# A change to a kernel

A Trainium2 kernel in Tile. Each change is traced through the code before it is run; then its result is given, and at the end why.

## The inputs

From the reference program:

~~~python
D_MODEL = 1024
BATCH = 1
SEQ = 2048
DEPTH = 2
DEC_BATCH = 8
DEC_SEQ = 8
PAST_LEN = 16384
PAGE_SIZE = 128
N_MIXERS = 2
N_LAYERS_A = (DEPTH + N_MIXERS - 1) // N_MIXERS
N_LAYERS_B = DEPTH // N_MIXERS
A_HEADS = 8
A_DK = 128
A_DV = 128
A_QK = A_HEADS * A_DK
A_VW = A_HEADS * A_DV
A_CONV_CH = 2 * A_QK + A_VW
CONV_W = 4
A_PROJ = A_CONV_CH + A_VW + 2 * A_HEADS
B_HEADS = 4
B_DK = 256
B_DV = 512
B_QK = B_HEADS * B_DK
B_VW = B_HEADS * B_DV
B_PROJ = 2 * B_QK + 2 * B_VW
CHUNK = 64
ROPE_BASE = 10000.0
EPS = 1e-6
F32 = jnp.float32
kernel_name = 'hybrid_gdn_retention_step'
_drawn_inputs = setup_inputs
def setup_inputs(seed: int = 0) -> dict:
    key = jax.random.key(seed)
    ks = jax.random.split(key, 16)
    nrm = jax.random.normal
    dt = jnp.exp(jax.random.uniform(ks[8], (N_LAYERS_A, A_HEADS), F32,
                                    math.log(1e-3), math.log(1e-1)))
    return {
        'x_prompt': nrm(ks[0], (BATCH, SEQ, D_MODEL), F32),
        'x_sample': nrm(ks[1], (DEC_BATCH, DEC_SEQ, D_MODEL), F32),
        'state_gdn_ssm': 0.1 * nrm(ks[2], (N_LAYERS_A, DEC_BATCH, A_HEADS, A_DK, A_DV), F32),
        'state_gdn_conv': nrm(ks[3], (N_LAYERS_A, DEC_BATCH, CONV_W - 1, A_CONV_CH), F32),
        'state_ret': 0.1 * nrm(ks[4], (N_LAYERS_B, DEC_BATCH, B_HEADS, B_DK, B_DV), F32),
        'norm_w': 1.0 + 0.02 * nrm(ks[5], (DEPTH, D_MODEL), F32),
        'w_in_a': nrm(ks[6], (N_LAYERS_A, D_MODEL, A_PROJ), F32) * D_MODEL ** -0.5,
        'conv_w_a': nrm(ks[7], (N_LAYERS_A, CONV_W, A_CONV_CH), F32) * CONV_W ** -0.5,
        'a_log_a': jnp.log(jax.random.uniform(ks[9], (N_LAYERS_A, A_HEADS), F32, 1.0, 16.0)),
        'dt_bias_a': dt + jnp.log(-jnp.expm1(-dt)),
        'onorm_a': 1.0 + 0.02 * nrm(ks[10], (N_LAYERS_A, A_DV), F32),
        'w_out_a': nrm(ks[11], (N_LAYERS_A, A_VW, D_MODEL), F32) * A_VW ** -0.5,
        'w_in_b': nrm(ks[12], (N_LAYERS_B, D_MODEL, B_PROJ), F32) * D_MODEL ** -0.5,
        'onorm_b': 1.0 + 0.02 * nrm(ks[13], (N_LAYERS_B, B_HEADS, B_DV), F32),
        'w_out_b': nrm(ks[14], (N_LAYERS_B, B_VW, D_MODEL), F32) * B_VW ** -0.5,
        'final_norm_w': 1.0 + 0.02 * nrm(ks[15], (D_MODEL,), F32),
    }
def setup_inputs(seed=0):
    import zlib
    import numpy as np
    out = dict(_drawn_inputs(seed))
    spreads = {}
    factors = {'onorm_a': 3.314, 'onorm_b': 6.04, 'final_norm_w': 2.848}
    for name, (base, spread) in spreads.items():
        noise = np.random.default_rng([zlib.crc32(name.encode()), seed]).standard_normal(out[name].shape)
        drawn = base * np.exp(spread * noise) if base else spread * noise
        out[name] = __import__('jax').numpy.asarray(drawn.astype(out[name].dtype))
    for name, factor in factors.items():
        out[name] = (out[name] * factor).astype(out[name].dtype)
    return out
~~~

## The kernel

This version passes the check below. Parts that the changes do not touch are left out, as marked.

~~~python
import math
from contextlib import ExitStack
import numpy as np
import concourse.bass as bass
import concourse.tile as tile
from concourse import mybir
from concourse._compat import with_exitstack
F32 = mybir.dt.float32
F32R = mybir.dt.float32r
AF = mybir.ActivationFunctionType
ALU = mybir.AluOpType
SEQ = 2048
D = 1024
NS = 64
AH = 8
BH = 4
EPS = 1e-6
TB = 512
PAST = 16384.0
_OUTS = lambda S: [
    ("yT", (D, S + NS)),
    ("ssm_p", (AH, 128, 128)),
# ... lines 23 to 28 left out
class _Pipe:
    def __init__(self, tc):
        self.tc = tc
        self.t = 0.0
        self.tasks = []
    def add(self, gen, prio, deps=(), lat=0.0, hp=0):
        k = _Task(gen, prio, [d for d in deps if d is not None and not d.done], self.t + lat, hp)
        self.tasks.append(k)
        return k
    def _runnable(self):
        return [k for k in self.tasks if all(d.done for d in k.deps)]
    def _step(self, k):
        try:
            if k.hp:
                with self.tc.high_priority(offset=k.hp):
                    k.ready = self.t + next(k.gen)
            else:
                k.ready = self.t + next(k.gen)
        except StopIteration:
            k.done = True
            self.tasks.remove(k)
    def pump(self):
        while True:
            c = [k for k in self._runnable() if k.ready <= self.t]
            if not c:
                return
            self._step(min(c, key=lambda k: (k.prio, k.ready)))
    def wait(self, *ks):
        for k in ks:
            while k is not None and not k.done:
                self.pump()
                if not k.done:
                    self.t = max(self.t, min(x.ready for x in self._runnable()))
    def drain(self):
        while self.tasks:
            self.wait(self.tasks[0])
class _Task:
    def __init__(self, gen, prio, deps, ready, hp):
        self.gen, self.prio, self.deps, self.ready, self.hp, self.done = gen, prio, deps, ready, hp, False
@with_exitstack
def tile_hybrid(ctx: ExitStack, tc: tile.TileContext, a: dict, S: int):
    nc = tc.nc
    V, ACT, PL = nc.vector, nc.scalar, nc.gpsimd
    NB = S // TB
    SBO = 2
    XC = TB + NS
    pipe = _Pipe(tc)
    def mm(out, lhsT, rhs, start=True, stop=True):
        ins = nc.tensor.matmul(out, lhsT, rhs, start=start, stop=stop)
        n = rhs.free_size()
        pipe.t += (max(0.4167 * n, 107.0) if rhs.dtype == F32R else max(1.667 * n, 110.0)) / 1000.0
        if PIN:
            tc.keep_in_program_order(ins)
        return ins
    def tr(out, x):
        p = x.shape[0]
        ins = nc.tensor.transpose(out, x, ident[:p, :p])
        pipe.t += 0.11
        if PIN:
            tc.keep_in_program_order(ins)
    cst = ctx.enter_context(tc.tile_pool(name="cst", bufs=1))
    sb = ctx.enter_context(tc.tile_pool(name="sb", bufs=1))
    dr = ctx.enter_context(tc.tile_pool(name="dr", bufs=1, space=bass.MemoryType.DRAM))
    ab = ctx.enter_context(tc.tile_pool(name="ab", bufs=1))
    ps = ctx.enter_context(tc.tile_pool(name="ps", bufs=1, space=bass.MemoryType.PSUM))
    def pp(name):
        return ps.tile([128, 512], F32, tag="pp", bufs=3, name=name)
    def pf(name):
        return ps.tile([128, 512], F32, tag="f", bufs=2, name=name)
    def pc(name):
        return ps.tile([128, 512], F32, tag="c", bufs=1, name=name)
    def po(name):
        return ps.tile([128, 512], F32, tag="o", bufs=2, name=name)
    def until(task):
        while task is not None and not task.done:
            yield 0.3
    v3 = lambda t, b: t.rearrange("p (a b) -> p a b", b=b)
    blk = lambda t: t.rearrange("p (g s) -> p g s", s=32)[:, :, 0:8]
    oct_ = lambda t: t.rearrange("p (g s) -> p g s", s=8)
    x1p_d = dr.tile([D, S + NS], F32, name="x1p_d")
    x1_d = dr.tile([D, S + NS], F32, name="x1_d")
    def const(name, shape, src, pool=cst):
        t = pool.tile(list(shape), F32, name=name)
        nc.sync.dma_start(t, src)
        return t
    mhalf = cst.tile([128, 8], F32, name="mhalf")
    phalf = cst.tile([128, 8], F32, name="phalf")
    PL.memset(mhalf, -0.5)
    ACT.activation(phalf, mhalf, AF.Copy, scale=-1.0)
    pre0 = []
    for k in range(2):
        t = ab.tile([128, 4, XC], F32, tag=f"OG{k}", name=f"x0{k}")
        for j in range(4):
            rows = slice((4 * k + j) * 128, (4 * k + j + 1) * 128)
            nc.sync.dma_start(t[:, j, :TB], a["xT"][rows, :TB])
            if j == 0:
                nc.sync.dma_start(t[:, :, TB:], a["xT"][512 * k : 512 * (k + 1), S : S + NS].rearrange("(j p) t -> p j t", p=128))
            pre0.append(t[:, j, :])
            if k == 0 and j == 0:
                ones = const("ones", (128, 128), a["masks"][:, 1, :])
    ident = const("ident", (128, 128), a["masks"][:, 0, :])
    nw = const("nw", (128, 2, 8), a["norm_w"])
    ssB = cst.tile([128, NB, 4], F32, name="ssB")
    ssBs = cst.tile([64, 1], F32, name="ssBs")
    wn, xn_ = [0, 2], [0, 3]
    def xst(name):
        k = xn_[0] % xn_[1]
        xn_[0] += 1
        return (pa if k == 3 else sb).tile([128, XC], F32, tag=f"xst{k}", name=name)
    def wtile():
        k = wn[0] % wn[1]
        wn[0] += 1
        return (pa if k == 2 else sb).tile([128, 2, 1024], F32R, tag=f"w{k}", name="w")
    def wload(src):
        raw = sb.tile([128, 1024], F32, tag="wraw", bufs=2, name="wraw")
        w = wtile()
        nc.sync.dma_start(raw, src)
        ACT.copy(w[:, 0, :], raw)
        V.tensor_tensor(w[:, 1, :], raw, w[:, 0, :].bitcast(F32), op=ALU.subtract)
        return w
    def wload_ba():
        raw = sb.tile([128, 1024], F32, tag="wraw", bufs=2, name="wraw")
        w = wtile()
        r3, w3 = v3(raw[:, :512], 64), v3(w[:, 0, :], 128)
        nc.sync.dma_start(raw[:, :512], a["w_ba"])
        ACT.copy(w3[:, :, :64], r3)
        V.tensor_tensor(w3[:, :, 64:], r3, w3[:, :, :64].bitcast(F32), op=ALU.subtract)
        return w
    def split(hi, lo, x):
        ACT.copy(hi, x)
        V.tensor_tensor(lo, x, hi.bitcast(F32), op=ALU.subtract)
    PASSES = ((0, 0), (0, 1), (1, 0))
    def passes(w, k, ba):
        if ba:
            c = 128 * k
            both, hi = (w[:, 0, c : c + 128], 0, 128), (w[:, 0, c : c + 64], 1, 64)
            return (both, hi) if k == 0 else (hi, both)
        return [(w[:, wl, k * 128 : (k + 1) * 128], xl, 128) for wl, xl in PASSES]
    def proj(wk, xk, nk, width, second=pp):
        ss = [(0, width)] if width <= 512 else [(0, width // 2), (width // 2, width)]
        pst = [pp("pp"), second("pp")][: len(ss)]
        for k in range(nk):
            for i, (wl, xl) in enumerate(PASSES):
                for (s, e), p in zip(ss, pst):
                    mm(p[:, : e - s], wk(k, wl), xk(k, xl)[:, s:e],
                       start=(k == 0 and i == 0), stop=(k == nk - 1 and i == 2))
            if k < nk - 1:
                pipe.pump()
        return [(p, s, e) for (s, e), p in zip(ss, pst)]
    def colproj2(ws, xk, width, ba=False):
        h = width // 2
        if width <= 512:
            pst = [[(pp("pp2"), 0, width)] for _ in ws]
        else:
            pst = [[(pp("pp2"), 0, h), (pp("pp2"), h, width)], [(pp("pp2"), 0, h), (po("pp2"), h, width)]]
        for k in range(8):
            for j, (w, out) in enumerate(zip(ws, pst)):
                ks = passes(w, k, ba and j == 0)
                for i, (wk, xl, m) in enumerate(ks):
                    for p, s, e in out:
                        mm(p[:m, : e - s], wk, xk(k, xl)[:, s:e],
# ... lines 190 to 192 left out
        return pst
    def colproj(src, xk, width, second=pp):
        w = wload(src)
        return proj(lambda k, wl: w[:, wl, k * 128 : (k + 1) * 128], xk, 8, width, second)
    def pieces(pst, lo, hi):
        out = []
        for p, s, e in pst:
            l, h = max(s, lo), min(e, hi)
            if l < h:
                out.append((p[:, l - s : h - s], l - lo, h - lo))
        return out
    def rstd_of(ms, out, rows, n):
        V.tensor_scalar(ms, ms, 1.0 / D, EPS, op0=ALU.mult, op1=ALU.add)
        PL.tensor_tensor(out, ms, mhalf[:rows, :n], op=ALU.pow)
    def bcast_rstd(r, rs, name):
        rb = sb.tile([128, XC], F32, tag="rb", name=name)
        p = pf("rbp")
        for c in range(4):
            tr(p[:, c * 128 : (c + 1) * 128], r[:, c : c + 1].to_broadcast([128, 128]))
        ACT.copy(rb[:, :TB], p)
        if rs is not None:
            p = pf("rbs")
            tr(p[:, :NS], rs.to_broadcast([64, 128]))
            ACT.copy(rb[:, TB:], p[:, :NS])
        return rb
    def build_xn(src, n, layer, rb, width, pre=None):
        xn = []
        for k in range(8):
            if pre is not None:
                xs = pre[k]
            else:
                xs = xst("xs")
                nc.sync.dma_start(xs[:, :TB], src[k * 128 : (k + 1) * 128, n * TB : (n + 1) * TB])
                if width > TB:
                    nc.sync.dma_start(xs[:, TB:], src[k * 128 : (k + 1) * 128, S : S + NS])
            t = sb.tile([128, XC], F32, tag="tmp", bufs=2, name="xt")
            V.scalar_tensor_tensor(t[:, :width], xs[:, :width], nw[:, layer, k : k + 1], rb[:, :width],
                                   op0=ALU.mult, op1=ALU.mult)
            if k % 2 == 0:
                xp = sb.tile([128, 2, 2, XC], F32R, tag=f"xn{k // 2}", name=f"xn{k // 2}")
# ... lines 233 to 235 left out
        return xn
    w0 = [wload_ba(), wload(a["w_in_a"][8])]
    fnw = const("fnw", (128, 8), a["fnw"])
    sa = ExitStack()
    pa = sa.enter_context(tc.tile_pool(name="pa", bufs=1))
    dA = ctx.enter_context(tc.tile_pool(name="dA", bufs=2, space=bass.MemoryType.DRAM))
# ... lines 242 to 246 left out
    slot = const("slot", (128, 5), a["slot"], pa)
# ... lines 248 to 254 left out
    tail = pa.tile([128, 24, 3], F32, name="tail")
    PL.memset(tail, 0.0)
    CS = dr.tile([24, 128, NS], F32, name="CS")
    ZS = pa.tile([128, AH, NS], F32, name="ZS")
    Sst = []
    for g in range(4):
        s = pa.tile([128, 2, 128], F32, name=f"Sst{g}")
        Sst.append(s)
    stA = [None, None]
    def stats_A(n, cs):
        if cs[0] == 0:
            stA[0] = sb.tile([128, 8], F32, tag="ss", bufs=2, name="ss")
            stA[1] = sb.tile([128, 8], F32, tag="rr", bufs=2, name="rr")
        ss, rr = stA
        for c in cs:
            xt = sb.tile([128, 1024], F32, tag="wraw", bufs=2, name="xnat")
            r0 = n * TB + c * 128
            nc.sync.dma_start(xt, a["x_nat"][r0 : r0 + 128, :])
            ACT.activation(xt, xt, AF.Square, accum_out=ss[:, c : c + 1])
        if cs[-1] == 3:
            rstd_of(ss[:, 0:4], rr[:, 0:4], 128, 4)
    def stats_0(pre):
        acc = sb.tile([128, XC], F32, tag="rb", name="acc0")
        for k in range(8):
            sqsum(acc, pre[k], k)
        p = pf("csum")
        ss = sb.tile([128, 8], F32, tag="ss", bufs=2, name="ss")
        rr = sb.tile([128, 8], F32, tag="rr", bufs=2, name="rr")
# ... lines 283 to 290 left out
    def gates(ba, nq, samp, out):
        N8 = nq * 8
        def sm(name, keep=False):
            tag = ("s_" if samp and keep else "g_") + name
            return pa.tile([128, 4, 8], F32, tag=tag, bufs=1 if samp or not keep else 2, name=name)[:, :nq, :]
# ... lines 296 to 301 left out
        gt = pa.tile([128, 4, 40], F32, tag="gt", name="gt")[:, :nq, :]
        ACT.copy(gt, gp[:, :nq, 64:104])
        V.tensor_tensor(gt, gt, gp[:, :nq, 0:40], op=ALU.add)
        bb, aa = gt[:, :, 0:8], gt[:, :, 32:40]
        beta, xa, ax, e, u = sm("beta", True), sm("xa"), sm("ax"), sm("e"), sm("u")
        lu, nd, g = sm("lu"), sm("nd"), sm("g")
        V.tensor_tensor(xa, aa, bc(dtb), op=ALU.add)
        V.scalar_tensor_tensor(ax, xa, -1.0, xa, op0=ALU.mult, op1=ALU.max)
        ACT.activation(e, ax, AF.Exp, scale=-1.0)
        V.tensor_scalar(u, e, 1.0, None, op0=ALU.add)
# ... lines 312 to 314 left out
        V.tensor_tensor(nd, nd, u, op=ALU.mult)
        V.tensor_tensor(lu, lu, nd, op=ALU.subtract)
        V.scalar_tensor_tensor(lu, xa, 0.0, lu, op0=ALU.max, op1=ALU.add)
        V.tensor_tensor(g, lu, bc(nega), op=ALU.mult)
        if samp:
            V.tensor_scalar(g, g, slot[:, 4:5], None, op0=ALU.mult)
        ACT.activation(beta, bb, AF.Exp, scale=-1.0)
        V.tensor_scalar(beta, beta, 1.0, None, op0=ALU.add)
# ... lines 323 to 339 left out
        gr = pa.tile([32, 128], F32, tag="gr", name="gr")
        V.tensor_copy(gr[:N8], gtp[:N8, :128])
        Gd = dA.tile([4, 8, 128], F32, tag="Gds" if samp else "Gd", name="Gd")
# ... lines 343 to 346 left out
    def front_k(x, gt, nq, hsl, samp):
        nh = hsl.stop - hsl.start
        QK = x.QK
        u8 = lambda t: v3(t, nh)
        Gb = ab.tile([128, 8, 128], F32, tag="gd", bufs=2, name="Gb")
        for q in range(nq):
            nc.sync.dma_start(Gb[:, q * nh : (q + 1) * nh, :], gt["Gd"][q, hsl].partition_broadcast(128))
        dec = ab.tile([128, 8, 128], F32, tag="gd", bufs=2, name="dec")
        x.Kd = Kd = pa.tile([128, 8, 128], F32, tag="Kd", bufs=2, name="Kd")
        n2 = pa.tile([128, 8], F32, tag="n2", bufs=2, name="n2")
# ... lines 357 to 365 left out
        V.tensor_scalar(n2, n2, EPS, None, op0=ALU.add)
        rc = pa.tile([128, 8], F32, tag="rc", bufs=2, name="rc")
        V.reciprocal(rc, n2)
        Bv = pa.tile([128, 8], F32, tag="Bv", bufs=2, name="Bv")
        V.tensor_tensor(u8(Bv), gt["beta"][:, :, hsl], u8(rc), op=ALU.mult)
        nk = pa.tile([128, 8], F32, tag="nk", bufs=2, name="nk")
        PL.tensor_tensor(nk, n2, phalf, op=ALU.pow)
        kds = pa.tile([128, 8], F32, tag="kds", bufs=2, name="kds")
        V.tensor_tensor(u8(kds), gt["ks"][:, :, hsl], u8(Bv), op=ALU.mult)
        X = ab.tile([128, 8, 128], F32, tag="X", bufs=2, name="X")
# ... lines 376 to 381 left out
        V.tensor_tensor(dec, dec, Bv.unsqueeze(2).to_broadcast([128, 8, 128]), op=ALU.mult)
# ... lines 383 to 390 left out
        if samp:
            x.el = pa.tile([128, 8, 4], F32, tag="el", name="el")
            V.tensor_copy(x.el.unsqueeze(3), Gb.rearrange("p u (g s) -> p u g s", s=32)[:, :, :, 7:8])
        x.X, x.dec, x.Gb, x.nk, x.kds = X, dec, Gb, nk, kds
    def front_x(x, samp):
        X = x.X
        sl = dA.tile([4, 8, 32, 32], F32, tag="sl", name="sl")
# ... lines 398 to 400 left out
        LP = ab.tile([128, 32, 32], F32, tag="LP", name="LP")
        VP = pa.tile([128, 32, 8], F32, tag="VP", name="VP")
# ... lines 403 to 406 left out
        for m in range(nst):
            n = nst - m
            ncol = m // 4 + 1
            tm = pa.tile([128, 256], F32, tag="tm", name="tm")
# ... lines 411 to 415 left out
        XP = v3(pa.tile([128, 256], F32, tag="tm", name="XP"), 32)
        ACT.copy(XP, VP.rearrange("p r c -> p c r"))
        sx = dA.tile([32, 8, 4, 32], F32, tag="sx", name="sx")
# ... lines 419 to 427 left out
        VD = pa.tile([128, 8, 64], F32, tag="VD", name="VD")
        PL.memset(VD[0:32, :, 32:64], 0.0)
        V.transpose(VD[0:32, :, 0:32], X[0:32, :, 0:32])
        V.transpose(VD[32:64, :, 32:64], X[32:64, :, 32:64])
# ... lines 432 to 461 left out
    def front_q(x):
        QK, dec, Gb, kds = x.QK, x.dec, x.Gb, x.kds
        Am = pa.tile([128, 8, 128], F32, tag="Am", name="Am")
        Kd = x.Kd
        eq = pa.tile([128, 8], F32, tag="eq", bufs=2, name="eq")
# ... lines 467 to 484 left out
    def front_v(x, VTq):
        vn = pa.tile([128, 8, 128], F32, tag="vn", name="vn")
# ... lines 487 to 498 left out
    def post(gen):
        posts.append(pipe.add(gen, 1, [posts[-1]]))
    def gdn_on(o, u0, x):
        ss = pa.tile([128, 2], F32, tag="oss", bufs=2, name="oss")
        on = pa.tile([128, 2, 128], F32, tag="on", bufs=2, name="on")
        for j in range(2):
            ACT.activation(on[:, j, :], o[:, j, :], AF.Square, scale=128.0 ** -0.5, accum_out=ss[:, j : j + 1])
        so = pa.tile([128, 2], F32, tag="so", bufs=2, name="so")
        PL.tensor_tensor(so, ss, x.eq[:, u0 : u0 + 2], op=ALU.add)
        PL.tensor_tensor(so, so, mhalf[:, :2], op=ALU.pow)
        V.tensor_tensor(on, o, so.unsqueeze(2).to_broadcast([128, 2, 128]), op=ALU.mult)
        return on
    def gdn_post(on, fin, z=None):
        yield LAT_O
        yield from until(z)
        oT = v3(pf("oT"), 128)
        for j in range(2):
            tr(oT[:, j, :], on[:, j, :])
        fin(oT)
    def chain(n, g, x, gt, OG):
        eGl = gt["eGl"]
        hsl = slice(2 * g, 2 * g + 2)
        S_ = Sst[g]
        QK, X, Am, Kd, vn = x.QK, x.X, x.Am, x.Kd, x.vn
        for c in range(4):
# ... lines 524 to 529 left out
            else:
                for hh in range(2):
                    mm(ks[:, hh, :], QK[:, u0 + hh, 0, :], S_[:, hh, :])
                cy = pa.tile([128, 2, 128], F32, tag="cy", name="cy")
# ... lines 534 to 544 left out
            y = pa.tile([128, 2, 128], F32, tag="y", name="y")
# ... lines 546 to 557 left out
            def fin(oT, c=c):
                og = pa.tile([128, 2, 128], F32, tag="og", bufs=2, name="og")
                tk = slice(c * 128, (c + 1) * 128)
                V.scalar_tensor_tensor(og, oT[:, 0:2], onA[:, 0:1], x.Z[:, :, tk], op0=ALU.mult, op1=ALU.mult)
                split(OG[:, :, 0, tk], OG[:, :, 1, tk], og)
            post(gdn_post(on, fin, x.z))
            yield LAT_C
# ... lines 565 to 567 left out
    def sample_cs(ct):
        cs = pa.tile([128, 4, NS], F32, tag="cp", bufs=2, name="cs")
        nc.sync.dma_start(cs, CS[ct : ct + 4].rearrange("c p t -> p c t"))
        return cs
    def sample_qkv(s, x):
        QK = ring(x).rearrange("p a b c -> p (a b c)")[:, :2048].rearrange("p (u t d) -> p u t d", u=8, t=2)
        PL.memset(QK, 0.0)
        for t in range(2):
            cs = sample_cs(8 * (1 - t) + 4 * s)
            for u in range(8):
                tok = slice(32 * (u // 4), 32 * (u // 4) + 32)
                PL.tensor_copy(blk(QK[:, u, t, :]), oct_(cs[:, u % 4, tok]))
        x.QK = QK
    def sample_v(s, q):
        VT = pa.tile([128, TB], F32, tag="acc", bufs=2, name="VTs")
        VT = v3(VT, 128)
        PL.memset(VT, 0.0)
        cs = sample_cs(16 + 4 * s)
        for u in range(4):
            PL.tensor_copy(blk(VT[:, u, :]), oct_(cs[:, u, 32 * q : 32 * q + 32]))
        return lambda u: VT[:, u, :]
    def chain_s(s, x):
        QK, X, Am, Kd, vn = x.QK, x.X, x.Am, x.Kd, x.vn
        for up in range(4):
# ... lines 592 to 612 left out
            cy = pa.tile([128, 2, 128], F32, tag="cy", name="cy")
# ... lines 614 to 620 left out
            y = pa.tile([128, 2, 128], F32, tag="y", name="y")
# ... lines 622 to 627 left out
            for j in range(2):
                st = S4[j]
                ye = pa.tile([128, TB], F32, tag="acc", bufs=2, name="ye")
# ... lines 631 to 639 left out
            def fin(oT, u0=u0, tok=tok):
                for j in range(2):
                    h = 4 * s + (u0 + j) % 4
                    V.scalar_tensor_tensor(oct_(ZS[:, h, tok]), blk(oT[:, j, :]), onA[:, 0:1],
                                           oct_(ZS[:, h, tok]), op0=ALU.mult, op1=ALU.mult)
            post(gdn_post(on, fin))
    def conv_tile(pst, ct, dst, samp):
        acc = pa.tile([128, TB], F32, tag="acc", bufs=2, name="acc")
        if not samp:
            (ap, _, _), = pst
            ACT.activation(acc, ap, AF.Copy, scale=cw[:, ct, 3:4])
            for j in (2, 1, 0):
                sh = 3 - j
                V.scalar_tensor_tensor(acc[:, sh:], ap[:, : TB - sh], cw[:, ct, j : j + 1], acc[:, sh:],
                                       op0=ALU.mult, op1=ALU.add)
                V.scalar_tensor_tensor(acc[:, :sh], tail[:, ct, j:], cw[:, ct, j : j + 1], acc[:, :sh],
                                       op0=ALU.mult, op1=ALU.add)
            ACT.copy(tail[:, ct, :], ap[:, TB - 3 : TB])
            ACT.activation(dst, v3(acc, 128), AF.Silu)
            return
        p = pa.tile([128, 3 + TB], F32, tag="cp", bufs=2, name="cp")
        PL.tensor_copy(p[:, 0:3], tail[:, ct, :])
        for ap, s, e in pieces(pst, 0, TB):
            ACT.copy(p[:, 3 + s : 3 + e], ap)
            ACT.activation(acc[:, s:e], ap, AF.Copy, scale=cw[:, ct, 3:4])
        PL.tensor_copy(tail[:, ct, :], p[:, TB : TB + 3])
        for j in (2, 1, 0):
            V.scalar_tensor_tensor(acc, p[:, j : j + TB], cw[:, ct, j : j + 1], acc, op0=ALU.mult, op1=ALU.add)
        ACT.activation(dst, v3(acc, 128), AF.Silu)
        if samp:
            (ap, _, _), = pieces(pst, TB, XC)
            q = pa.tile([128, 8, 11], F32, tag="cps", name="cps")
            PL.tensor_copy(q[:, :, 0:3], v3(cst_in[:, ct, :], 3))
            ACT.copy(q[:, :, 3:11], v3(ap, 8))
            PL.tensor_copy(v3(cst_in[:, ct, :], 3), q[:, :, 8:11])
            as_ = pa.tile([128, 8, 8], F32, tag="as", bufs=2, name="as_")
            V.tensor_scalar(as_, q[:, :, 3:11], cw[:, ct, 3:4], None, op0=ALU.mult)
            for j in (2, 1, 0):
                V.scalar_tensor_tensor(as_, q[:, :, j : j + 8], cw[:, ct, j : j + 1], as_,
                                       op0=ALU.mult, op1=ALU.add)
            ACT.activation(as_, as_, AF.Silu)
            nc.sync.dma_start(CS[ct], as_.rearrange("p b t -> p (b t)"))
    def outproj_A(n, r, OG):
        width = XC if n == SBO else TB
        acc = sb.tile([128, XC], F32, tag="rb", name="ssacc") if r == 1 else None
        if n == SBO:
            for k in range(2):
                split(OG[k][:, :, 0, TB:], OG[k][:, :, 1, TB:], ZS[:, 4 * r + 2 * k : 4 * r + 2 * k + 2, :])
        for cp in range(4):
            w = wload(a["w_out_a"][r, cp])
            for ci in range(2):
                ct = 2 * cp + ci
                pst = proj(lambda k, wl: w[:, wl, (ci * 4 + k) * 128 : (ci * 4 + k + 1) * 128],
                           lambda k, xl: OG[k // 2][:, k % 2, xl, :], 4, width)
                rows = slice(ct * 128, (ct + 1) * 128)
                src = a["xT"] if r == 0 else x1p_d
                dst = x1p_d if r == 0 else x1_d
                xs = xst("xr")
                nc.sync.dma_start(xs[:, :TB], src[rows, n * TB : (n + 1) * TB])
                if width > TB:
                    nc.sync.dma_start(xs[:, TB:], src[rows, S : S + NS])
                for p, s, e in pst:
                    V.tensor_tensor(xs[:, s:e], xs[:, s:e], p[:, : e - s], op=ALU.add)
                nc.sync.dma_start(dst[rows, n * TB : (n + 1) * TB], xs[:, :TB])
                if width > TB:
                    nc.sync.dma_start(dst[rows, S : S + NS], xs[:, TB:])
                if r == 1:
                    sqsum(acc[:, :width], xs[:, :width], ct)
                pipe.pump()
        if r == 1:
            pipe.add(colsum(acc, n, width > TB), 2, lat=4.0)
    def sqsum(acc, x, k):
        if k == 0:
            ACT.activation(acc, x, AF.Square)
        else:
            t = sb.tile([128, XC], F32, tag="tmp", bufs=2, name="sqt")
            t = t[:, : acc.shape[1]]
            ACT.activation(t, x, AF.Square)
            V.tensor_tensor(acc, acc, t, op=ALU.add)
    def colsum(acc, n, samp):
        p = pf("csum")
        for c in range(4):
            mm(p[:, c : c + 1], acc[:, c * 128 : (c + 1) * 128], ones[:, 0:1])
        V.tensor_copy(ssB[:, n, :], p[:, 0:4])
        if samp:
            mm(p[:64, 4:5], acc[:, TB:XC], ones[:, 0:1])
            V.tensor_copy(ssBs, p[:64, 4:5])
        yield 0.0
    pend = []
    groups = []
    rb = stats_0(pre0)
    last = dict(fk=None, fx=None, fq=None, ch=None)
    def add_front(x, gt, nq, hsl, samp):
        x.fk = pipe.add(front_k(x, gt, nq, hsl, samp), 3, [x.g, last["fq"]], LAT_E, hp=HP_K)
        x.fx = pipe.add(front_x(x, samp), 2, [x.fk, last["fx"]], hp=HP_X)
        last["fx"] = x.fx
    def add_fq(x):
        x.fq = pipe.add(front_q(x), 4, [x.fk, last["ch"]], LAT_E, hp=HP_Q)
        last["fq"] = x.fq
    zprev = [None]
    slots = [None] * 3
    head = [0]
    def flush_A(keep):
        while len(pend) > keep:
            pn, pr, pair = pend.pop(0)
            for x in pair:
                pipe.wait(x.ch)
                pipe.wait(x.lp)
            outproj_A(pn, pr, [x.OG for x in pair])
            for x in pair:
                x.free = True
    def ring(x):
        k = head[0] % 3
        head[0] += 1
        old = slots[k]
        if old is not None and not old.free:
            if old.samp:
                pipe.wait(old.ch)
            else:
                flush_A(0)
        slots[k] = x
        x.free = False
        pool = pa if k == 2 else ab
        return pool.tile([128, 2, 2, XC], F32 if x.samp else F32R, tag=f"OG{k}", name=f"OG{k}")
    def z_proj(x, samp):
        if zprev[0] is not None:
            pipe.wait(zprev[0].ch)
            pipe.wait(zprev[0].lp)
        zprev[0] = x
        x.Z = pa.tile([128, 2, TB], F32, tag="Z", name="Z")
# ... lines 770 to 779 left out
    for n in range(NB):
# ... lines 781 to 787 left out
        else:
            pst, *first = colproj2([wload_ba(), wload(a["w_in_a"][8])], xk, width, ba=True)
        ba = sb.tile([128, XC], F32, tag="tmp", bufs=2, name="ba")
        for ap, s, e in pieces(pst, 0, TB):
# ... lines 792 to 794 left out
        if samp:
            bas = pa.tile([128, 256], F32, tag="tm", name="bas").rearrange("p (q g s) -> p q g s", q=2, s=32)[:104]
            PL.memset(bas, 0.0)
            (ap, _, _), = pieces(pst, TB, XC)
            V.tensor_copy(bas[:, :, :, 0:8], ap[:104].rearrange("p (q g t) -> p q g t", q=2, t=8))
            gts = {}
            gtask_s = pipe.add(gates(bas.rearrange("p q g s -> p (q g s)"), 2, True, gts), 0, [gtask])
        for g in range(4):
# ... lines 803 to 811 left out
            x.QK = ab.tile([128, 8, 2, 128], F32, tag="QK", bufs=2, name="QK")
# ... lines 813 to 828 left out
            VT = pa.tile([128, 2, TB], F32, tag="VT", name="VT")
# ... lines 830 to 839 left out
            if g == 3:
                z_proj(x, samp)
            x.OG = ring(x)
            x.ch = pipe.add(chain(n, g, x, gt, x.OG), 0, [x.fv, x.fx, last["ch"]], hp=HP_C)
            last["ch"] = x.ch
            if g == 0 and n in (SBO - 1, SBO):
# ... lines 846 to 860 left out
    def finish_A():
        wn[:], xn_[:] = [0, 2], [0, 3]
        flush_A(0)
        pipe.drain()
        nc.sync.dma_start(a["conv_p"].rearrange("c p j -> p c j"), tail)
        sa.close()
    gam = a["gam"]
    B = Grp()
    def open_B():
        finish_A()
        pb = ctx.enter_context(tc.tile_pool(name="pb", bufs=1))
        B.pb = pb
        B.rmask = const("rmask", (128, 4, 128), a["rmask"], pb)
        B.rsc = const("rsc", (128, 4, 3), a["rsc"], pb)
        B.kms = const("kms", (128, 4, 5), a["kms"], pb)
        S23 = pb.tile([128, 2, 2, 512], F32, name="S23")
        B.S = [pb.tile([128, 2, 512], F32, name=f"Sr{h}") for h in range(2)] + [S23[:, 0], S23[:, 1]]
        B.xas = pb.tile([128, 8, NS], F32, name="xas")
        nc.sync.dma_start(B.xas, x1_d[:, S : S + NS].rearrange("(k p) t -> p k t", p=128))
    onB = const("onB", (128, 4, 4), a["onorm_b"])
    def rope(pair, c, sn, outs, lo, hi, v=lambda t: t):
        for (p0, s, e), (p1, _, _) in zip(pieces(pair[0], lo, hi), pieces(pair[1], lo, hi)):
            n = e - s
            for out, (f0, f1), op in ((outs[0], (c, sn), ALU.subtract), (outs[1], (sn, c), ALU.add)):
                t = [sb.tile([128, XC], F32, tag="tmp", bufs=2, name="rt")[:, :n] for _ in range(2)]
                V.tensor_tensor(t[0], p0, f0[:, s:e], op=ALU.mult)
                V.tensor_tensor(t[1], p1, f1[:, s:e], op=ALU.mult)
                V.tensor_tensor(out(s, e), v(t[0]), v(t[1]), op=op)
    def ret_on(o, h, col):
        pb = B.pb
        ss = pb.tile([128, 1], F32, tag="oss", bufs=2, name="oss")
        on = pb.tile([128, 512], F32, tag="on", name="on")
        ACT.activation(on, o, AF.Square, scale=512.0 ** -0.5, accum_out=ss)
        so = pb.tile([128, 1], F32, tag="so", bufs=2, name="so")
        PL.tensor_tensor(so, ss, B.rsc[:, h, col : col + 1], op=ALU.add)
        PL.tensor_tensor(so, so, mhalf[:, :1], op=ALU.pow)
        ACT.activation(on, o, AF.Copy, scale=so)
        return on
    def ret_post(on, fin):
        yield LAT_O
        oT = v3(pf("oT"), 128)
        for d in range(4):
            tr(oT[:, d, :], on[:, d * 128 : (d + 1) * 128])
        fin(oT)
    def ret_prompt(n, h, QR, KR, Vt, GT, OG):
        pb, S_ = B.pb, B.S[h]
        gC = float(gam[h] ** 128)
        for c in range(4):
# ... lines 909 to 913 left out
            Kt = pb.tile([128, 2, 256], F32R, tag="Kt", name="Kt")
# ... lines 915 to 920 left out
            A = pb.tile([128, 128], F32, tag="A", name="A")
            Ah = pb.tile([128, 2, 128], F32R, tag="Ah", name="Ah")
            V.tensor_tensor(A, ap, B.rmask[:, h, :], op=ALU.mult)
            split(Ah[:, 0], Ah[:, 1], A)
            if not first:
                Qc = pb.tile([128, 2, 2, 128], F32R, tag="Qc", name="Qc")
                split(Qc[:, 0], Qc[:, 1], QR[:, :, tk])
                Sc = [pb.tile([128, 2, 512], F32R, tag=t, name="Sc") for t in ("Vsh", "st")]
# ... lines 929 to 932 left out
            if not first:
                for k in range(2):
                    for i, (ql, sl) in enumerate(PASSES):
                        mm(o, Qc[:, ql, k], Sc[k][:, sl], start=(k == 0 and i == 0), stop=False)
            for i, (al, vl) in enumerate(PASSES):
                mm(o, Ah[:, al], Vt[:, c, vl], start=(first and i == 0), stop=(i == 2))
            yield from until(posts[-1])
            on = ret_on(o, h, 0)
            for k in range(2):
                p = po("p") if k == 0 else pf("p")
                for i, (al, vl) in enumerate(PASSES):
                    mm(p, Kt[:, al, k * 128 : (k + 1) * 128], Vt[:, c, vl], start=(i == 0), stop=(i == 2))
                if first:
# ... lines 946 to 948 left out
            def fin(oT, tk=tk):
                og = sb.tile([128, XC], F32, tag="tmp", bufs=2, name="og")
                og = v3(og[:, :TB], 128)
                V.tensor_tensor(og, oT, GT[:, :, tk], op=ALU.mult)
                for d in range(2):
                    split(OG[d][:, :, 0, tk], OG[d][:, :, 1, tk], og[:, 2 * d : 2 * d + 2, :])
            post(ret_post(on, fin))
            yield 1.0
        if n == NB - 1:
            nc.sync.dma_start(a["ret_p"][h].rearrange("(k p) v -> p k v", p=128), S_)
    def ret_sample(h, QRs, KRs, vraw, GTs, OG, rms):
# ... lines 960 to 962 left out
        V3 = pb.tile([128, 2, 512], F32R, tag="Vsh", name="V3")
        r3s = pb.tile([128, 2, 512], F32, tag="st", name="r3")
# ... lines 965 to 978 left out
        As = sb.tile([128, XC], F32, tag="tmp", bufs=2, name="As")[:, :256]
        V.tensor_tensor(As, ap, rms, op=ALU.mult)
        Ash = pb.tile([128, 256], F32R, tag="Ash", name="Ash")
        ACT.copy(Ash, As)
        V.tensor_tensor(Ash[64:128], As[64:128], Ash[64:128].bitcast(F32), op=ALU.subtract)
        K3 = pb.tile([128, 2, 256], F32R, tag="kTs", name="K3")
# ... lines 985 to 989 left out
        def load(i):
            if i >= 16:
                return
            if i % 5 < 2:
                if i % 5 == 0:
                    st2.append(pb.tile([128, 2, 512], F32, tag="st", name="st"))
                st = st2[-1][:, i % 5]
            else:
                st = xst("st")[:, :512]
            b, k = 4 * (i // 8) + i % 4, i // 4 % 2
            nc.sync.dma_start(st, a["state_ret"][b, h, k * 128 : (k + 1) * 128, :])
            loads.append(st)
        for i in range(5):
            load(i)
        yield 6.0
        for half in range(2):
            o = po("os")
            mm(o, Ash[:, half * 128 : (half + 1) * 128], V3[:, half], start=True, stop=False)
            for k in range(2):
                yield LAT_ST
                i0 = 8 * half + 4 * k
                t = pipe.t
                def query(b4):
                    r = slice(32 * b4, 32 * b4 + 32)
                    return mm(o[r], QRs[:, k, half * 128 + 32 * b4 : half * 128 + 32 * b4 + 32], loads[i0 + b4],
                              start=False, stop=(k == 1))
                last_in = query(3)
                with tc.issue_after(last_in.ins):
                    for b4 in range(3):
                        query(b4)
                pipe.t = t + 1.0
                for b4 in range(4):
                    i = i0 + b4
                    st = loads[i]
                    Kt = pb.tile([128, 128], F32R, tag=("Kt", "Qc")[b4 % 2], name="Kts")
                    ACT.activation(Kt, K3[:, half, k * 128 : (k + 1) * 128].bitcast(F32), AF.Copy,
                                   scale=B.kms[:, h, b4 : b4 + 1])
                    yield 0.8
                    p = pc("ps") if b4 % 2 == 0 else pf("ps")
                    mm(p, Kt, V3[:, half])
                    V.scalar_tensor_tensor(st, st, g8, p, op0=ALU.mult, op1=ALU.add)
                    nc.sync.dma_start(a["ret_s"][4 * half + b4, h, k * 128 : (k + 1) * 128, :], st)
                    if i:
                        load(i + 4)
            yield from until(posts[-1])
            on = ret_on(o, h, 2)
            def fin(oT, half=half):
                og = pb.tile([128, 4, 32], F32, tag="ogs", name="ogs")
                V.tensor_tensor(og.rearrange("p d (g t) -> p d g t", t=8),
                                oT.rearrange("p d (g s) -> p d g s", s=32)[:, :, :, 0:8],
                                GTs[:, :, 32 * half : 32 * half + 32].rearrange("p d (g t) -> p d g t", t=8),
                                op=ALU.mult)
                cs = slice(TB + 32 * half, TB + 32 * half + 32)
                for d in range(2):
                    split(OG[d][:, :, 0, cs], OG[d][:, :, 1, cs], og[:, 2 * d : 2 * d + 2, :])
            post(ret_post(on, fin))
    def outproj_half(h, OG, xa, acc, ts):
        for cp in range(4):
            w = wload(a["w_out_b"][h, cp])
            for ci in range(2):
                ct = 2 * cp + ci
                (p, _, _), = proj(lambda k, wl: w[:, wl, (ci * 4 + k) * 128 : (ci * 4 + k + 1) * 128],
                                  lambda k, xl: OG[k // 2][:, k % 2, xl, ts], 4, ts.stop - ts.start)
                V.tensor_tensor(xa[:, ct, ts], xa[:, ct, ts], p[:, : ts.stop - ts.start], op=ALU.add)
                sqsum(acc[:, ts], xa[:, ct, ts], ct)
                pipe.pump()
    def outproj_B(h, OG, xa, width, acc):
        sacc = B.pb.tile([128, 256], F32, tag="rms", name="sacc")[:, :NS] if h == 0 and width > TB else None
        for cp in range(4):
            w = wload(a["w_out_b"][h, cp])
            for ci in range(2):
                ct = 2 * cp + ci
                pst = proj(lambda k, wl: w[:, wl, (ci * 4 + k) * 128 : (ci * 4 + k + 1) * 128],
                           lambda k, xl: OG[k // 2][:, k % 2, xl, :], 4, width)
                for p, s, e in pieces(pst, 0, TB):
                    V.tensor_tensor(xa[:, ct, s:e], xa[:, ct, s:e], p, op=ALU.add)
                if acc is not None:
                    sqsum(acc[:, :TB], xa[:, ct, :], ct)
                if width > TB:
                    (p, _, _), = pieces(pst, TB, XC)
                    V.tensor_tensor(B.xas[:, ct, :], B.xas[:, ct, :], p, op=ALU.add)
                    if sacc is not None:
                        sqsum(sacc, B.xas[:, ct, :], ct)
                pipe.pump()
        if sacc is not None:
            pipe.add(final_s(sacc), 2, lat=3.0)
    def final(n, xa, acc, ts=slice(0, TB)):
        cs = range(ts.start // 128, ts.stop // 128)
        p = pf("csum")
        ss = sb.tile([128, 8], F32, tag="ss", bufs=2, name="ss")
        rr = sb.tile([128, 8], F32, tag="rr", bufs=2, name="rr")
        for c in cs:
            mm(p[:, c : c + 1], acc[:, c * 128 : (c + 1) * 128], ones[:, 0:1])
        u = slice(cs[0], cs[-1] + 1)
        V.tensor_copy(ss[:, u], p[:, u])
        rstd_of(ss[:, u], rr[:, u], 128, len(cs))
        yield 3.0
        rb = pf("rbF")
        for c in cs:
            tr(rb[:, c * 128 : (c + 1) * 128], rr[:, c : c + 1].to_broadcast([128, 128]))
        for k in range(8):
            rows = slice(k * 128, (k + 1) * 128)
            V.scalar_tensor_tensor(xa[:, k, ts], xa[:, k, ts], fnw[:, k : k + 1], rb[:, ts], op0=ALU.mult, op1=ALU.mult)
            nc.sync.dma_start(a["yT"][rows, n * TB + ts.start : n * TB + ts.stop], xa[:, k, ts])
    def final_s(acc):
        pb = B.pb
        p = pf("csums")
        ss = sb.tile([128, 8], F32, tag="ss", bufs=2, name="ss")[:64, :1]
        rr = sb.tile([128, 8], F32, tag="rr", bufs=2, name="rr")[:64, :1]
        mm(p[:64, 0:1], acc, ones[:, 0:1])
        V.tensor_copy(ss, p[:64, 0:1])
        rstd_of(ss, rr, 64, 1)
        yield 3.0
        p = pf("rbs")
        tr(p[:, :NS], rr.to_broadcast([64, 128]))
        rb = pb.tile([128, 2, NS], F32, tag="KRs", name="rbS")[:, 0]
        V.tensor_copy(rb, p[:, :NS])
        for k in range(8):
            V.scalar_tensor_tensor(B.xas[:, k, :], B.xas[:, k, :], fnw[:, k : k + 1], rb, op0=ALU.mult, op1=ALU.mult)
        nc.sync.dma_start(a["yT"][:, S : S + NS].rearrange("(k p) t -> p k t", p=128), B.xas)
    def ret_rb(n):
        ss = sb.tile([128, 8], F32, tag="ss", bufs=2, name="ss")
        rr = sb.tile([128, 8], F32, tag="rr", bufs=2, name="rr")
        V.tensor_copy(ss[:, 0:4], ssB[:, n, :])
        rstd_of(ss[:, 0:4], rr[:, 0:4], 128, 4)
        V.tensor_copy(ss[:64, 4:5], ssBs)
        rstd_of(ss[:64, 4:5], rr[:64, 4:5], 64, 1)
        return bcast_rstd(rr, rr[:64, 4:5], "rbB")
    pendB = []
    css = cst.tile([128, 2, NS], F32, name="css")
    nc.sync.dma_start(css, a["rope"][:, :, S : S + NS])
    lastret = None
    ftask = None
    xn = build_xn(x1_d, 0, 1, ret_rb(0), XC)
    def flush_B():
        (pn, ph, pOG, pxa, pw, ptask) = pendB.pop(0)
        pipe.wait(ptask)
        pipe.wait(posts[-1])
        acc = sb.tile([128, XC], F32, tag="rb", name="facc") if ph == 3 else None
        if ph == 3 and pn == NB - 1:
            for s0 in (0, TB // 2):
                ts = slice(s0, s0 + TB // 2)
                outproj_half(ph, pOG, pxa, acc, ts)
                pipe.add(final(pn, pxa, acc, ts), 2, lat=2.0)
            return ftask
        outproj_B(ph, pOG, pxa, pw, acc)
        if ph == 3:
            return pipe.add(final(pn, pxa, acc), 2, lat=2.0)
        return ftask
    for n in range(NB):
        xk = lambda k, xl: xn[k][:, xl, :]
        for h in range(4):
            start = n == 0 and h == 0
            samp = (3 - h) * NB // 4 == n
            width = XC if samp else TB
            pb = None if start else B.pb
            if start:
                pipe.wait(groups[-2].ch)
            GT = ab.tile([128, 4, TB], F32, tag="QK", bufs=2, name="GT")
            if samp:
                QRs = pb.tile([128, 2, 256], F32, tag="QRs", name="QRs")
                KRs = pb.tile([128, 2, 256], F32, tag="KRs", name="KRs")
                GTs = pb.tile([128, 4, NS], F32, tag="GTs", name="GTs")
                PL.memset(QRs, 0.0)
                rms = pb.tile([128, 256], F32, tag="rms", name="rms")
                nc.sync.dma_start(rms, a["rms"][:, h, :])
            ahead = []
            for d in range(4):
                if h == 0 and d == 0:
                    ahead = colproj2([wload(a["w_qkg"][16 + 4 * h + j]) for j in range(2)], xk, width)
                pst = ahead.pop(0) if ahead else colproj(a["w_qkg"][16 + 4 * h + d], xk, width)
                for p, s, e in pieces(pst, 0, TB):
                    ACT.activation(GT[:, d, s:e], p, AF.Silu)
                V.tensor_scalar(GT[:, d, :], GT[:, d, :], onB[:, h, d : d + 1], None, op0=ALU.mult)
                if samp:
                    (p, _, _), = pieces(pst, TB, XC)
                    ACT.activation(GTs[:, d, :], p, AF.Silu)
                    V.tensor_scalar(GTs[:, d, :], GTs[:, d, :], onB[:, h, d : d + 1], None, op0=ALU.mult)
                pipe.pump()
            for kind in range(2):
                pair = []
                for j in range(2):
                    pair.append(colproj(a["w_qkg"][kind * 8 + 2 * h + j], xk, width, (pp, po)[j]))
                    pipe.pump()
                if start and kind == 0:
                    pipe.wait(groups[-2].ch)
                    pipe.wait(groups[-1].fq)
                    pipe.wait(groups[-1].fx)
                if h == 0 and kind == 0:
                    cs = ab.tile([128, 2, TB], F32, tag="LP", name="cs")
                    nc.sync.dma_start(cs, a["rope"][:, :, n * TB : (n + 1) * TB])
                dst = ab.tile([128, 2, TB], F32, tag=("X", "gd")[kind], bufs=2, name=("QR", "KR")[kind])
                rope(pair, cs[:, 0], cs[:, 1], [(lambda s, e, j=j: dst[:, j, s:e]) for j in range(2)], 0, TB)
                if kind == 0:
                    QR = dst
                else:
                    KR = dst
# ... lines 1187 to 1203 left out
            Vt = pb.tile([128, 4, 2, 512], F32R, tag="Vt", name="Vt")
            pv = [pp("pv"), pp("pv"), pp("pv"), po("pv")]
            pvs = po("pvs") if samp else None
            for kp in range(4):
                w = wload(a["w_v"][h, kp])
                for kk in range(2):
                    k = 2 * kp + kk
# ... lines 1211 to 1218 left out
                    if samp:
                        for i, (xl, wl) in enumerate(PASSES):
                            mm(pvs[:64], xn[k][:, xl, TB:XC], w[:, wl, wk],
                               start=(k == 0 and i == 0), stop=(k == 7 and i == 2))
# ... lines 1223 to 1225 left out
            if samp:
                vraw = pb.tile([128, 512], F32, tag="kTs", name="vraw")[:64]
# ... lines 1228 to 1233 left out
            if h == 0:
                pipe.wait(ftask)
                xa = pb.tile([128, 8, TB], F32, tag="xa", name="xa")
                for k in range(8):
                    rows = slice(k * 128, (k + 1) * 128)
                    nc.sync.dma_start(xa[:, k, :], x1_d[rows, n * TB : (n + 1) * TB])
            if end:
                OG = [sb.tile([128, 2, 2, XC], F32R, tag=f"xn{k}", name=f"OG{k}") for k in range(2)]
            else:
                OG = [ab.tile([128, 2, 2, XC], F32R, tag=f"OG{k}", name=f"OG{k}") for k in range(2)]
            lastret = pipe.add(ret_prompt(n, h, QR, KR, Vt, GT, OG), 0, [lastret], 2.0)
            if samp:
                lastret = pipe.add(ret_sample(h, QRs, KRs, vraw, GTs, OG, rms), 0, [lastret])
            pendB.append((n, h, OG, xa, width, lastret))
        if n + 1 < NB:
            xn = nxt
# ... lines 1250 to 1252 left out
PIN = False
LAT_E = 4.0
LAT_SUB = 51.0
LAT_K = 5.5
LAT_T = 0.8
LAT_Q = 0.7
LAT_SUBS = 20.0
LAT_M = 1.8
LAT_C = 2.0
LAT_O = 4.3
HP_C = 0
HP_X = 0
HP_Q = 0
HP_K = 0
LAT_ST = 2.0
LAT_R = 4.2
def _consts(S):
    i = np.arange(128)
    f = np.float32
    same = (i[:, None] // 32) == (i[None, :] // 32)
# ... lines 1273 to 1281 left out
    slot = np.zeros((128, 5), f)
# ... lines 1283 to 1311 left out
    pos = np.concatenate([np.arange(S, dtype=f), np.tile(f(PAST) + np.arange(8, dtype=f), 8)])
# ... lines 1313 to 1315 left out
def kernel(**inputs):
    import concourse.bacc as _bacc
    from concourse.bass_utils import run_bass_kernel_spmd as _run
    S = SEQ
# ... lines 1320 to 1332 left out
    arrays = dict(
# ... lines 1334 to 1338 left out
        w_v=wv.transpose(3, 0, 2, 1, 4).reshape(4, 4, 128, 1024),
        w_out_b=g["w_out_b"][0].reshape(4, 4, 128, 4, 2, 128).transpose(0, 3, 2, 4, 1, 5).reshape(4, 4, 128, 1024),
        norm_w=g["norm_w"].reshape(2, 8, 128).transpose(2, 0, 1),
        fnw=g["final_norm_w"].reshape(8, 128).T,
# ... lines 1343 to 1352 left out
    for k, v in arrays.items():
        v = np.ascontiguousarray(v)
        feed["in_" + k] = v
        aps[k] = nc.dram_tensor("in_" + k, v.shape, mybir.dt.from_np(v.dtype), kind="ExternalInput").ap()
    for k, shape in _OUTS(S):
        aps[k] = nc.dram_tensor("out_" + k, shape, F32, kind="ExternalOutput").ap()
# ... lines 1359 to 1375 left out
~~~

## The check

Each version is built for the chip and then run in the instruction-level simulator with its race detector on. The run must end, and the outputs must be finite and agree with the reference within bounds. A version can fail by a data race, a semaphore race, a deadlock, NaN or inf, wrong values, a read of memory that it has not written, or a refusal by the build. The simulator fills memory that was never written with NaN and refuses most reads of bytes that still belong to an earlier tile. Tile gives a tile its slot at its first write; tiles of one tag take their slots in the order in which the code first writes them, while other ready work may be reordered; a deadlock over slots is found when the kernel is built.

## Change 1, to the kernel above

~~~diff
--- before.py
+++ after.py
@@ -139,9 +139,9 @@
         k = wn[0] % wn[1]
         wn[0] += 1
         return (pa if k == 2 else sb).tile([128, 2, 1024], F32R, tag=f"w{k}", name="w")
-    def wload(src):
+    def wload(src, w=None):
         raw = sb.tile([128, 1024], F32, tag="wraw", bufs=2, name="wraw")
-        w = wtile()
+        w = wtile() if w is None else w
         nc.sync.dma_start(raw, src)
         ACT.copy(w[:, 0, :], raw)
         V.tensor_tensor(w[:, 1, :], raw, w[:, 0, :].bitcast(F32), op=ALU.subtract)
@@ -1043,9 +1043,8 @@
                 for d in range(2):
                     split(OG[d][:, :, 0, cs], OG[d][:, :, 1, cs], og[:, 2 * d : 2 * d + 2, :])
             post(ret_post(on, fin))
-    def outproj_half(h, OG, xa, acc, ts):
-        for cp in range(4):
-            w = wload(a["w_out_b"][h, cp])
+    def outproj_half(ws, OG, xa, acc, ts):
+        for cp, w in enumerate(ws):
             for ci in range(2):
                 ct = 2 * cp + ci
                 (p, _, _), = proj(lambda k, wl: w[:, wl, (ci * 4 + k) * 128 : (ci * 4 + k + 1) * 128],
@@ -1127,9 +1126,11 @@
         pipe.wait(posts[-1])
         acc = sb.tile([128, XC], F32, tag="rb", name="facc") if ph == 3 else None
         if ph == 3 and pn == NB - 1:
+            extra = sb.tile([128, 2, 1024], F32R, tag="xn2", name="w")
+            ws = [wload(a["w_out_b"][ph, cp], extra if cp == 3 else None) for cp in range(4)]
             for s0 in (0, TB // 2):
                 ts = slice(s0, s0 + TB // 2)
-                outproj_half(ph, pOG, pxa, acc, ts)
+                outproj_half(ws, pOG, pxa, acc, ts)
                 pipe.add(final(pn, pxa, acc, ts), 2, lat=2.0)
             return ftask
         outproj_B(ph, pOG, pxa, pw, acc)
~~~

### Trace

1. Hunks in order.
   - `wload(src, w=None)`: the target tile may be passed in; otherwise `wtile()` supplies tag `w{k}`. The raw staging tile (tag `wraw`, two slots) is unchanged.
   - `outproj_half(ws, ...)`: it takes a list of loaded weight tiles and loads nothing itself.
   - `flush_B`, last block only: `extra` takes tag `xn2` in `sb`, shape [128, 2, 1024] F32R. Four `wload` calls run before the two half-token passes, the fourth into `extra`. Both halves read all four tiles.

2. Is `extra` legal in its slot? Its size is 2·1024·4 = 8192 bytes per partition. Tag `xn2` already holds `[128, 2, 2, XC]` with XC = 576, which is 2·2·576·4 = 9216 bytes. A tag's slot is sized to its largest tile, so there is no growth. The dtype is F32R as in `wtile`, and `w[:, 0, :]` and `w[:, 1, :]` index it the same way. The ScalarE copy and VectorE subtract write SBUF from SBUF inputs, all starting at partition 0. This closes.

3. Who else holds `xn2` at that time? `build_xn` writes tags `xn0` to `xn3`, and the printed readers are the projections of the block through `xk` and `xn[k][:, xl, TB:XC]`. With `if end:` the last head's OG takes `xn0` and `xn1` only. The branch runs for `ph == 3 and pn == NB - 1`, where pn = 3 since NB = 2048/512 = 4. That entry is appended after head 3's projections were coded, so the readers of the old `xn2` tile precede the new one in the code. Tile makes the first write of `extra` wait for that tile's release. `if n + 1 < NB: xn = nxt` shows no next block after n = 3. This access closes on the printed lines.

4. Staging: four `raw` tiles on two slots. Raw 0 and raw 1 take both slots. Raw 2 needs raw 0 released, and raw 0's accessors are its DMA, the copy and the subtract for cp 0. None of these depends on a matmul of the new loop. Raw 3 likewise needs only raw 1's copy and subtract. Staging alone makes no cycle.

5. How many `w` slots exist in this phase? At the start `wn, xn_ = [0, 2], [0, 3]`. `wtile` computes `k = wn[0] % wn[1]`, and k = 2 takes its tile from `pa`. `finish_A`, called by `open_B`, sets `wn[:], xn_[:] = [0, 2], [0, 3]` and ends with `sa.close()`, which closes `pa`. The rest of `open_B` is printed and leaves `wn` alone. So the printed lines give the retention phase two weight tags, `w0` and `w1`, each in `sb` with `bufs=1`. The companion count agrees: `ret_sample` keeps five state tiles ahead, two from `st` and three from `xst`, matching `xn_[1] = 3`. Lines 1187 to 1203 and 1250 to 1252 are left out and are not guessed at.

6. Running the list with two tags. Let the counter be even on entry; the odd case swaps the names.
   - cp 0: `w0`, tile W0.
   - cp 1: `w1`, tile W1.
   - cp 2: `w0` again, tile W2, needing W0's slot.
   - cp 3: `extra`, with no call to `wtile`.
   
   Before the change each `outproj_half` loaded cp 0 to cp 3 in turn, and each tile's readers ended before the second next load was coded. Now W0 has readers in both halves.

7. When is W0 released? Its release depends on all its accessors. These are its copy and subtract, the matmuls for ct 0 and ct 1 in half 0 (tokens 0 to 255), and those for ct 0 and ct 1 in half 1 (tokens 256 to 511). W2's first write, `ACT.copy(w[:, 0, :], raw)`, must wait for the last of those matmuls.

8. Could the scheduler run half 1 of W0 early and so free it? Each `proj` with width 256 takes one `pp("pp")` tile; `second("pp")` is called too, and the list is cut to `len(ss)` = 1, so the second is never written. The written `pp` tiles follow the code.
   - Half 0: ct 0 and ct 1 from W0, ct 2 and ct 3 from W1, ct 4 and ct 5 from W2, ct 6 and ct 7 from `extra`. These are written tiles 1 to 8.
   - Half 1: ct 0 from W0 is written tile 9, ct 1 is tile 10.
   
   Tiles of one tag are first written in code order, so tile 9 cannot be written before tile 5. Tile 5 is ct 4 of half 0, whose matmuls read W2. The three `pp` slots do not help, because the order of first writes binds whatever slots are free.

9. Closing the loop: W2's copy waits for W0's release. W0's release waits for half 1's ct 0 and ct 1. Those wait for the first write of tile 5. That matmul waits for W2's copy. This is a cycle, and it does not depend on timing. Tiles 1 to 4 can run, then nothing on this path can.

10. Could `wn[1]` matter in another way? With three tags the list would be W0, W1, a third tile and `extra`, all distinct, and the cycle would vanish. The use of one `extra` for cp 3 fits such a count. That third tag, however, comes from `pa`, which `sa.close()` has closed, and the printed reset says 2. The count stays two on the printed code.

11. Remaining places. The first half's `final` is still queued after its pass: it reads `acc[:, ts]` of its own half and writes `xa` of its own half, while half 1 touches the other columns. The `tmp` tiles of `sqsum` follow the same code order as before. The values and indices of the weights are the same, `a["w_out_b"][ph, cp]` with ph = 3. No wrong value arises here.

12. Weighing: `extra` over `xn2` closes by size and by the release of the older tile. The fault is the reuse of a single-slot `w` tag by cp 2 while cp 0's tile still has readers in the second half, with the `pp` order forbidding those readers from going first. It is met on every schedule and would be found while the kernel is built. The reservation is an unseen line that restores a third weight slot. The forecast is a deadlock over slots.

Verdict before the run: it deadlocks (chance of passing: 17 in 100).

### Result

The version deadlocked.

~~~text
DeadlockException: Deadlock detected!
Tile w_31923 (needed by I-31925, InstTensorCopy from kernel.py::146) is waiting for a slot of tag 'w0' of pool 'sb' (bufs=1); all of that tag's slots are held by w_31913.
If the tiles on a line above must be live at the same time, raise bufs= for their tag or give some of them another tag.
  line 1361, in kernel: with tile.TileContext(nc) as tc:
~~~

## Trying a fix

Steps 6 to 9 found this. The message's `w_31923` is W2 for cp 2, waiting at I-31925, the `ACT.copy` of `wload` on line 146; `w_31913` is W0, holding the one slot of `w0`. A repair must give cp 2 its own slot; `xn3` is as free as `xn2`.

~~~diff
--- before.py
+++ after.py
@@ -1127,6 +1127,6 @@
         acc = sb.tile([128, XC], F32, tag="rb", name="facc") if ph == 3 else None
         if ph == 3 and pn == NB - 1:
-            extra = sb.tile([128, 2, 1024], F32R, tag="xn2", name="w")
-            ws = [wload(a["w_out_b"][ph, cp], extra if cp == 3 else None) for cp in range(4)]
+            extra = [sb.tile([128, 2, 1024], F32R, tag=f"xn{k}", name="w") for k in (2, 3)]
+            ws = [wload(a["w_out_b"][ph, cp], extra[cp - 2] if cp >= 2 else None) for cp in range(4)]
             for s0 in (0, TB // 2):
                 ts = slice(s0, s0 + TB // 2)
~~~

The four weight tiles now sit in `w0`, `w1`, `xn2` and `xn3`, so no load waits for a matmul of either half. Each extra tile needs 8192 bytes in a slot of 9216, so SBUF does not grow. Both wait only for projections coded earlier. The remaining risk is a left-out use of `xn3`, or a fault that the deadlock hid; the printed `OG` takes only `xn0` and `xn1`, which makes a pass likely. Chance of passing: 91 in 100.

The patched version passed the check.

The run confirms that four distinct slots end the deadlock and that the outputs agree; the patched version was not run on a chip. The patch cures the fault, and one load still serves both halves. Only `xn3` is newly occupied. "A repair must give cp 2 its own slot" is too strong: cp 2 could keep sharing `w0` with cp 0 if cp 0 were reloaded for the second half into `xn3`. A reload through `wtile()` would not do: it would wait for W1 or W2, whose readers in the second half come after the first tile of that half in the order of `pp`.

## Why change 1 failed

The deciding rule is the one given with the check: a tile gets its slot at its first write, and tiles of one tag are first written in code order. It binds both the weight tag and `pp`. Before the change, `w = wload(a["w_out_b"][h, cp])` stood inside `outproj_half`, so each tile's readers stood in the code before the load that reused its tag, and two tags were enough.

The trace in hindsight. The forecast was right. Step 9 decided it, on the slot count of step 5, the reader list of step 7 and the `pp` order of step 8, all of which hold. The result settles the doubt of steps 5 and 10: no unseen line supplied a third weight slot that breaks the cycle. It also bears out step 6's assumption of an even counter, which puts cp 0 and cp 2 on `w0`. The patched version ran with `extra` tiles over `xn2` and `xn3` and passed, which agrees with steps 2, 3 and 11 on slot use and values.

To carry over. When weight loads are hoisted out of a loop so that a later pass reuses them, count the tiles live together against the slots that phase really has, after counters are reset and pools closed, and check whether first-write order on the output tag keeps the later readers from going first.
